# A two-layer trunk of S5 scan, retention, attention and MLPs

A Trainium2 kernel in Tile, and a series of changes to it. Each change is traced through the code, then its result is given.

The kernel streams weights in chunks by DMA; the Scalar and Vector engines split each into high and low float32r parts, and `mm3` forms a product from three matmuls into PSUM. Other work is placed in a plan by `at(tick, phase, fn)`, and each pass over a weight chunk advances one tick through `pre`, `mid` and `post`, so the plan fixes the order in which that work appears in the code. In the S5 branch, `state` fills `G` with block inputs, `s5_scan` runs the recurrence over `G` on the Vector engine, and `stage`, `mm`, `kern`, `load_m` and `local` build the outputs. Tiles of one tag share a fixed number of slots: `s1` has eight and `sc1` two in the even layer. Dependencies follow from the recorded reads and writes of each tile, taken in code order.

## The inputs

The reference program's inputs, by name, type and shape:

~~~text
x: float32 [1, 256, 2048]
ln_g: float32 [2, 2, 2048]
ln_b: float32 [2, 2, 2048]
mlp_w1: float32 [2, 2048, 8192]
mlp_w2: float32 [2, 8192, 2048]
even_w_in: float32 [1, 2048, 5120]
even_w_out: float32 [1, 2048, 2048]
s5_lambda_re: float32 [1, 2, 64, 64]
s5_lambda_im: float32 [1, 2, 64, 64]
s5_log_step: float32 [1, 2, 64]
s5_b_re: float32 [1, 2, 64, 64, 16]
s5_b_im: float32 [1, 2, 64, 64, 16]
s5_c_re: float32 [1, 2, 64, 16, 64]
s5_c_im: float32 [1, 2, 64, 16, 64]
s5_d: float32 [1, 64, 16]
s5_w_glu: float32 [1, 1024, 1024]
s5_b_glu: float32 [1, 1024]
ret_log_decay: float32 [1, 2, 4]
odd_w_in: float32 [1, 2048, 3072]
odd_w_out: float32 [1, 2048, 2048]
attn_sink: float32 [1, 16]
~~~

## The kernel

This version passes the check below. Parts that the changes do not touch are left out, as marked.

~~~python
import math
from contextlib import ExitStack
import numpy as np
import concourse.bass as bass
import concourse.bacc as bacc
import concourse.tile as tile
from concourse import mybir
from concourse.bass_utils import run_bass_kernel_spmd
F32 = mybir.dt.float32
F32R = mybir.dt.float32r
I32 = mybir.dt.int32
AF = mybir.ActivationFunctionType
ALU = mybir.AluOpType
AX = mybir.AxisListType
PSUM = bass.MemoryType.PSUM
DRAM = bass.MemoryType.DRAM
D = 2048
L = 256
FF = 8192
ALPHA = float(4.0 ** 0.25)
NG = FF // 1024
C_ID = 0
C_RC = 128
C_RS = C_RC + 256
C_DF = C_RS + 256
C_OC = C_DF + 512
C_OS = C_OC + 32
C_BAND = C_OS + 32
C_D16 = C_BAND + 512
C_END = C_D16 + 16
MAGIC = 12582912.0
# ... lines 32 to 38 left out
def unit(d, q):
    return q // 4 * 32 + d * 16 + q % 4 * 4
class Trunk:
    def __init__(self, tc, I, out):
        self.tc = tc
        self.nc = tc.nc
        self.I = I
        self.out = out
    def ps(self):
        return self.pp.tile([128, 512], F32, name="ps", tag="ps")
    def tt(self, o, a, b, op):
        self.nc.vector.tensor_tensor(o, a, b, op=op)
    def mul(self, o, a, b):
        self.tt(o, a, b, ALU.mult)
    def add(self, o, a, b):
        self.tt(o, a, b, ALU.add)
    def sub(self, o, a, b):
        self.tt(o, a, b, ALU.subtract)
    def ts(self, o, a, s1, op0, s2=None, op1=None):
        if s2 is None:
            self.nc.vector.tensor_scalar(o, a, s1, None, op0=op0)
        else:
            self.nc.vector.tensor_scalar(o, a, s1, s2, op0=op0, op1=op1)
    def stt(self, o, a, s, b, op0, op1):
        self.nc.vector.scalar_tensor_tensor(o, a, s, b, op0=op0, op1=op1)
    def split(self, hi, lo, src):
        self.nc.scalar.copy(hi, src)
        self.sub(lo, src, hi.bitcast(F32))
    def rsqrt(self, out, v, eps, w):
        ve = self.sm.tile([128, w], F32, name="rs_ve", tag="rs_ve")
        self.ts(ve, v, eps, ALU.add)
        self.nc.gpsimd.tensor_tensor(out, ve, self.mhalf[:, 0:w], op=ALU.pow)
    def load(self, dst, src):
        with self.tc.issue_after(self.last):
            self.nc.sync.dma_start(dst, src)
    def weight_order(self):
        r4, r2 = range(4), range(2)
# ... lines 76 to 79 left out
        for l in r2:
# ... lines 81 to 83 left out
            for g in range(NG + 1):
                if g < NG:
                    o += [("mlp_w1", l, n, kc) for n in (2 * g, 2 * g + 1) for kc in r4]
                if g > 0:
                    o += [("mlp_w2", l, 2 * g - 2 + kc, n) for n in r4 for kc in r2]
        return o
    OA, B0, B1, B2 = 3, 16, 22, 32
    LG, KL, LB, AH, LP = 4, 3, 3, 3, 5
    S4, AS, AT, AO = 6, 0, 6, 8
    IN0, SCAN, OUT0 = 7, 9, 17
    TD, VD, KN, LM, LO, SY, LY, BB = 3, 6, 7, 9, 16, 18, 21, 14
    ODD_OUT = [(0, 0), (0, 1), (0, 2), (1, 0), (1, 1), (1, 2), (0, 3), (1, 3), (2, 0), (2, 1), (2, 2), (2, 3)]
    def weights(self, name, *idx):
        while len(self.wready) <= self.ahead and self.wnext < len(self.worder):
            nm, *ix = self.worder[self.wnext]
            self.wnext += 1
            src = self.I[nm]
            for i in ix:
                src = src[i]
            self.wready.append(((nm, *ix), self.wload(src)))
        key, (ws, self.after) = self.wready.pop(0)
        assert key == (name, *idx), (key, name, idx)
        return ws
    def wload(self, src):
        nc = self.nc
        raw = self.wp.tile([128, 4, 512], F32, name="wraw", tag="wraw")
        self.last = nc.sync.dma_start(raw, src).ins
        res = []
        for b in range(2):
            pool = self.wpools[self.wcount % len(self.wpools)]
            self.wcount += 1
            hi = pool.tile([128, 2, 512], F32R, name="whi", tag="whi")
            lo = pool.tile([128, 2, 512], F32R, name="wlo", tag="wlo")
            src = raw[:, 2 * b:2 * b + 2, :]
            c = nc.scalar.copy(hi, src).ins
            d = nc.vector.tensor_tensor(lo, src, hi.bitcast(F32), op=ALU.subtract).ins
            res += [(hi[:, 0, :], lo[:, 0, :]), (hi[:, 1, :], lo[:, 1, :])]
        return res, (c, d)
    def mm3(self, o, a, b, first, last):
        nc = self.nc
        (ah, al), (bh, bl) = a, b
        nc.tensor.matmul(o, lhsT=ah, rhs=bh, start=first, stop=False)
        nc.tensor.matmul(o, lhsT=ah, rhs=bl, start=False, stop=False)
        nc.tensor.matmul(o, lhsT=al, rhs=bh, start=False, stop=last)
    def at(self, tick, phase, fn):
        self.plan.setdefault((tick, phase), []).append(fn)
    def run_phase(self, phase):
        with ExitStack() as st:
            for k in range(2):
                if self.OA >> k & 1 and self.after:
                    st.enter_context(self.tc.issue_after(self.after[k]))
            for fn in self.plan.pop((self.t, phase), ()):
                fn()
    def pre(self):
        self.t += 1
        self.run_phase(0)
    def mid(self):
        self.run_phase(1)
    def post(self):
        self.run_phase(2)
    def gemm_n(self, lhs, seq, nk, wsrc, evac):
        pss, done = {}, {}
        for n, kc in seq:
            ws = self.weights(*wsrc(n, kc))
            self.pre()
            if n not in pss:
                pss[n], done[n] = [self.ps(), self.ps()], 0
            for kk in range(4):
                if kk == 2:
                    self.mid()
                for m in range(2):
                    self.mm3(pss[n][m], lhs(kc * 4 + kk, m), ws[kk],
                             done[n] == 0 and kk == 0, done[n] == nk - 1 and kk == 3)
            done[n] += 1
            self.post()
            if done[n] == nk:
                for m in range(2):
                    evac(n, m, pss[n][m])
    def gemm_ms(self, lhs, ns, nk, wsrc, evac):
        ws = {}
        for m in range(2):
            for n in ns:
                ps = self.ps()
                for kc in range(nk):
                    if m == 0:
                        ws[n, kc] = self.weights(*wsrc(n, kc))
                    self.pre()
                    for kk in range(4):
                        if kk == 2:
                            self.mid()
                        self.mm3(ps, lhs(kc * 4 + kk, m), ws[n, kc][kk],
                                 kc == 0 and kk == 0, kc == nk - 1 and kk == 3)
                    self.post()
                evac(n, m, ps)
    def gemm_t(self, rhs, n, nk, wsrc, evac):
        nc = self.nc
        pss = [self.ps().rearrange("p (a b) -> p a b", a=2) for _ in range(2)]
        for kc in range(nk):
            ws = self.weights(*wsrc(n, kc))
            self.pre()
            for kk in range(4):
# ... lines 185 to 199 left out
    def new_xT(self):
        self.xh = [self.gp.tile([128, 8, 256], F32R, name="xh", tag="s8") for _ in range(2)]
        self.xl = [self.gp.tile([128, 8, 256], F32R, name="xl", tag="s8") for _ in range(2)]
    def xT_chunk(self, src, m, c):
        ps = self.ps()
        for j in range(4):
            self.nc.tensor.transpose(ps[:, j * 128:(j + 1) * 128], src[:, j * 128:(j + 1) * 128], self.ident)
        ps = ps.rearrange("p (a b) -> p a b", a=4)
        k0 = (c % 2) * 4
        t = slice(m * 128, m * 128 + 128)
        self.split(self.xh[c // 2][:, k0:k0 + 4, t], self.xl[c // 2][:, k0:k0 + 4, t], ps)
    def x_lhs(self, k, m):
        t = slice(m * 128, m * 128 + 128)
        return self.xh[k // 8][:, k % 8, t], self.xl[k // 8][:, k % 8, t]
    def x_rhs(self, k):
        return self.xh[k // 8][:, k % 8, :], self.xl[k // 8][:, k % 8, :]
    def ln_params(self, pool, tags, l, i, final=False):
        def rows():
            self.lng = pool.tile([128, D], F32, name="lng", tag=tags[0])
            self.load(self.lng, self.I["ln_g"][l, i].partition_broadcast(128))
            self.lnb = pool.tile([128, D], F32, name="lnb", tag=tags[1])
            self.load(self.lnb, self.I["ln_b"][l, i].partition_broadcast(128))
        self.ln_rows = rows
        if final:
            rows()
            return
        self.lnT = self.sm.tile([128, 2, 16], F32, name="lnT", tag="lnT")
        self.load(self.lnT, self.I["ln_T"][l, i])
    def ln_stats(self, m, c):
        if c == 0:
            self.st[m] = self.sm.tile([128, 4, 6], F32, name="st", tag="st")
        self.nc.vector.bn_stats(self.st[m][:, c, :], self.acc[:, m, c * 512:(c + 1) * 512])
    def ln_chunk(self, m, c, mv, rstd):
        nc = self.nc
        ps = self.ps()
        for j in range(4):
            k = c * 4 + j
            nc.tensor.transpose(ps[:, j * 128:(j + 1) * 128], self.acc[:, m, k * 128:(k + 1) * 128], self.ident)
        v = self.scr[0].tile([128, 4, 128], F32, name="lnv", tag=self.scr[1])
        for j in range(4):
            k = c * 4 + j
            nc.scalar.activation(v[:, j, :], ps[:, j * 128:(j + 1) * 128], AF.Identity,
                                 bias=self.lnT[:, 1, k:k + 1], scale=self.lnT[:, 0, k:k + 1])
        k0 = (c % 2) * 4
        t = slice(m * 128, m * 128 + 128)
        self.split(self.xh[c // 2][:, k0:k0 + 4, t], self.xl[c // 2][:, k0:k0 + 4, t], v)
    def ln_gain(self, m, c):
        cs = slice(c * 512, (c + 1) * 512)
        a = self.acc[:, m, cs]
        self.mul(a, a, self.lng[:, cs])
        self.add(a, a, self.lnb[:, cs])
    def ln_apply(self, m, final=False, later=0):
        nc = self.nc
        mv = self.sm.tile([128, 2], F32, name="mv", tag="mv")
        nc.vector.bn_aggr(mv, self.st[m].rearrange("p a b -> p (a b)"))
        rstd = self.sm.tile([128, 1], F32, name="rstd", tag="rstd")
        self.rsqrt(rstd, mv[:, 1:2], 1e-5, 1)
        if m == 0 and not final:
            self.at(self.t + self.LP, 0, self.ln_rows)
        for c in range(4):
            cs = slice(c * 512, (c + 1) * 512)
            a = self.acc[:, m, cs]
            if final:
                self.stt(a, a, mv[:, 0:1], self.lng[:, cs], ALU.subtract, ALU.mult)
                self.stt(a, a, rstd, self.lnb[:, cs], ALU.mult, ALU.add)
                nc.sync.dma_start(self.out[m * 128:(m + 1) * 128, cs], a)
            else:
                self.ts(a, a, mv[:, 0:1], ALU.subtract, rstd, ALU.mult)
                self.at(self.t + min(c + 2, 4), 2 if c == 3 else 0,
                        lambda c=c: self.ln_chunk(m, c, mv, rstd))
                self.at(self.t + (14 if m == 0 else 8) + c + later, 1, lambda c=c: self.ln_gain(m, c))
    def evac_acc(self, m, n, ps, alpha):
        a = self.acc[:, m, n * 512:(n + 1) * 512]
        if alpha:
            self.stt(a, a, ALPHA, ps, ALU.mult, ALU.add)
        else:
            self.add(a, ps, a)
    def mlp(self, l, hp, final):
        nc = self.nc
        def up(g):
            hh = hp.tile([128, 8, 256], F32R, name="hh", tag="hh")
            hl = hp.tile([128, 8, 256], F32R, name="hl", tag="hl")
            def sq(ps):
                r = hp.tile([128, 512], F32, name="r", tag="r")
                s = hp.tile([128, 512], F32, name="s", tag="s")
                nc.scalar.activation(r, ps, AF.Relu)
                nc.gpsimd.tensor_tensor(s, r, r, op=ALU.mult)
                return s
            def evac_t(n, t, ps):
                s = sq(ps.rearrange("p a b -> p (a b)")).rearrange("p (a b) -> p a b", a=2)
                f = (n % 2) * 4 + t * 2
                self.split(hh[:, f:f + 2, :], hl[:, f:f + 2, :], s)
            def evac_n(n, m, ps):
                s = sq(ps)
                def tr():
                    pt = self.ps()
                    for i in range(4):
                        nc.tensor.transpose(pt[:, i * 128:(i + 1) * 128], s[:, i * 128:(i + 1) * 128], self.ident)
                    t = slice(m * 128, m * 128 + 128)
                    self.split(hh[:, 0:4, t], hl[:, 0:4, t], pt.rearrange("p (a b) -> p a b", a=4))
                self.at(self.t + 2, 0, tr)
            src = lambda n, kc: ("mlp_w1", l, n, kc)
            for n in (2 * g, 2 * g + 1):
                if n == 0:
                    self.gemm_ms(self.x_lhs, [n], 4, src, evac_n)
                else:
                    self.gemm_t(self.x_rhs, n, 4, src, evac_t)
            return hh, hl
        def down(g, H):
            hh, hl = H
            last = g == NG - 1
            def lhs(k, m):
                t = slice(m * 128, m * 128 + 128)
                return hh[:, k, t], hl[:, k, t]
            def evac(n, m, ps):
                self.evac_acc(m, n, ps, g == 0)
                if last:
                    self.ln_stats(m, n)
                    if n == 3:
                        self.ln_apply(m, final, self.LG)
            src = lambda n, kc: ("mlp_w2", l, g * 2 + kc, n)
            nb = 2 if last else 4
            self.gemm_n(lhs, [(n, kc) for n in range(nb) for kc in range(2)], 2, src, evac)
            if last:
                self.gemm_ms(lhs, [2, 3], 2, src, evac)
        prev = None
        for g in range(NG):
            H = up(g)
            if prev is not None:
                down(g - 1, prev)
            prev = H
        self.ln_params(self.gp, ("s8", "s8"), l, 1, final)
        if not final:
            self.new_xT()
        down(NG - 1, prev)
    def s5_tmp(self, nm):
        i = ("ex_x", "ex_n", "ex_r", "ex_q", "ex_s", "step", "y", "em1", "mag", "th").index(nm)
        if self.tmps[i // 4] is None:
            self.tmps[i // 4] = self.ep.tile([128, 4, 64], F32, name="tmps", tag="s1")
        return self.tmps[i // 4][:, i % 4, :]
    def s5_expm1(self, x, out_e=None, out_m1=None):
        t = self.s5_tmp
        xc, n, r, q, s = t("ex_x"), t("ex_n"), t("ex_r"), t("ex_q"), t("ex_s")
# ... lines 343 to 357 left out
    def cmul(self, o, x, y, t):
        (o_r, o_i), (x_r, x_i), (y_r, y_i) = o, x, y
        self.mul(t[0], x_r, y_r)
        self.mul(t[1], x_i, y_i)
        self.sub(o_r, t[0], t[1])
        self.mul(t[0], x_r, y_i)
        self.mul(t[1], x_i, y_r)
        self.add(o_i, t[0], t[1])
    def s5_params(self):
# ... lines 367 to 369 left out
        lam = ep.tile([128, 3, 64], F32, name="lam", tag="s1")
# ... lines 371 to 402 left out
        self.pw = ep.tile([128, 3, 9, 64], F32, name="pw", tag="pw")
# ... lines 404 to 416 left out
        self.z = ep.tile([128, 2, 64], F32, name="z", tag="s1")
# ... lines 418 to 426 left out
        for base, lo, cnt in ((1, 2, 1), (2, 3, 2), (4, 5, 4)):
            tt = [ep.tile([128, cnt, 64], F32, name=f"pwt{i}", tag="s1") for i in range(2)]
# ... lines 429 to 432 left out
        self.a8 = ep.tile([128, 2, 2, 64], F32, name="a8", tag="a8")
# ... lines 434 to 440 left out
    def s5_bbar(self):
        b = self.b_in
        self.bb = bb = self.gp.tile([128, 2, 64, 16], F32, name="bb", tag="s8")
        for h in range(4):
            cs = slice(16 * h, 16 * h + 16)
            tt = [self.ep.tile([128, 16, 16], F32, name=f"bbt{i}", tag="s2") for i in range(2)]
            z = tuple(self.z[:, r, cs].unsqueeze(2).to_broadcast([128, 16, 16]) for r in range(2))
            self.cmul((bb[:, 0, cs], bb[:, 1, cs]), (b[:, 0, cs], b[:, 1, cs]), z, tt)
            yield
    def s5_pow(self, r, c0, k0, rev):
        a = self.pw[:, r, k0:k0 + 8, c0:c0 + 4]
        if rev:
            a = a[:, ::-1, :]
        return a.rearrange("p k q -> p q k").unsqueeze(3).to_broadcast([128, 4, 8, 16])
    def s5_prod(self, o, x, c0, k0, rev, conj):
        ep = self.ep
        sm = self.sm.tile([128, 4, 16], F32, name="xs", tag="xs", bufs=1)
        self.add(sm, x[:, 0], x[:, 1])
        t = [ep.tile([128, 4, 8, 16], F32, name=f"xt{i}", tag="s2") for i in range(2)]
# ... lines 460 to 468 left out
        if conj:
            self.stt(o1, o1, -1.0, f(t[1]), ALU.mult, ALU.subtract)
        else:
            self.add(o1, o1, f(t[1]))
    def s5_in(self, d, q, tick, vtick):
        nc, ep = self.nc, self.ep
        c0 = unit(d, q)
        st = {}
        def make():
            st["F"] = Fm = ep.tile([128, 2, 4, 128], F32, name="Fm", tag="s4")
            self.s5_prod(Fm, self.bb[:, :, c0:c0 + 4], c0, 1, d == 0, False)
        def trans():
            st["T"] = FT = ep.tile([128, 8, 128], F32, name="FT", tag="s4")
            for r in range(2):
                ps = self.ps()
                for i in range(4):
                    nc.tensor.transpose(ps[:, i * 128:(i + 1) * 128], st["F"][:, r, i, :], self.ident)
                nc.scalar.copy(FT[:, r * 4:r * 4 + 4, :], ps.rearrange("p (a b) -> p a b", a=4))
        def state():
            V = self.ps()
            for r in range(2):
                for i in range(4):
                    g = (q * 4 + i) * 2
                    j = r * 4 + i
                    nc.tensor.matmul(V[:, j * 64:(j + 1) * 64], lhsT=st["T"][:, j, :],
                                     rhs=self.U[:, g:g + 2, :].rearrange("p a b -> p (a b)"), start=True, stop=True)
            V = V.rearrange("p (r i g j) -> p r i g j", r=2, i=4, g=2)
            for h in range(2):
                src = V[h * 64:(h + 1) * 64, :, :, h, :]
                if d == 1:
                    src = src[:, :, :, ::-1]
                nc.scalar.copy(self.G[h * 64:(h + 1) * 64, :, c0:c0 + 4, :], src)
        self.at(tick, 0, make)
        self.at(tick + self.TD // 3, self.TD % 3, trans)
        self.at(tick + self.VD // 3, self.VD % 3, state)
    def s5_scan(self, half, j0, j1):
        ep = self.ep
        ps = slice(32 * half, 32 * half + 32)
        a8 = self.a8[:, :, :, ps]
        G = self.G[:, :, ps, :]
        for j in range(j0, j1):
            t = ep.tile([128, 2, 2, 32], F32, name="sc1", tag="sc1")
            p = G[:, :, :, j - 1].unsqueeze(2).to_broadcast([128, 2, 2, 32])
            self.mul(t, p, a8)
            for x in range(2):
                self.add(G[:, :, :, j], G[:, :, :, j], t[:, x])
    def s5_out(self, q, tick):
        nc, ep = self.nc, self.ep
        st = {"E": [None, None], "c": [None, None]}
        def load_c(d):
            st["c"][d] = c = ep.tile([128, 2, 4, 16], F32, name="c", tag="s1")
            self.load(c, self.I["s5_c"][:, :, unit(d, q):unit(d, q) + 4])
        def make(d):
            c0 = unit(d, q)
            st["E"][d] = Em = ep.tile([128, 2, 4, 128], F32, name="Em", tag="s4")
            self.s5_prod(Em, st["c"][d], c0, 0, d == 1, True)
        def stage(d):
            c0 = unit(d, q)
            S = self.stg[d]
            for h in range(2):
                hs = slice(h * 64, (h + 1) * 64)
                kb = (0 if d == 0 else 64) + 16 * h
                nc.scalar.copy(S[hs, :, :, kb:kb + 16], self.bb[hs, :, c0:c0 + 4])
                yb = (32 if d == 0 else 0) + 32 * h
                if d == 0:
                    nc.scalar.copy(S[hs, :, :, yb + 1:yb + 32], self.G[hs, :, c0:c0 + 4, 0:31])
                else:
                    nc.scalar.copy(S[hs, :, :, yb:yb + 31], self.G[hs, :, c0:c0 + 4, 30::-1])
        def mm(d):
            if d == 0:
                st["YK"] = self.ps()
            YK, S = st["YK"], self.stg[d]
            for i in range(4):
                for r in range(2):
                    w = 128 if d == 0 and r == 0 else 96
                    nc.tensor.matmul(YK[:, i * 128 + 32 * d:i * 128 + 32 * d + w],
                                     lhsT=st["E"][d][:, r, i, :], rhs=S[:, r, i, 0:w],
                                     start=(d == 0 and i == 0 and r == 0),
                                     stop=(d == 1 and i == 3 and r == 1))
            if d == 1:
                YK = YK.rearrange("p (i x) -> p i x", i=4)
                st["KT"] = KT = ep.tile([128, 2, 4, 32], F32, name="KT", tag="s1")
                for e in range(2):
                    nc.scalar.copy(KT[:, e], YK[:, :, 96 * e:96 * e + 32])
                st["y1"] = y1 = ep.tile([128, 4, 64], F32, name="y1", tag="s1")
                nc.scalar.copy(y1, YK[:, :, 32:96])
        def kern():
            kt = self.ps()
            for d in range(2):
                nc.tensor.transpose(kt[:, d * 128:(d + 1) * 128],
                                    st["KT"][:, d].rearrange("p a b -> p (a b)"), self.ident)
            kc = ep.tile([128, 240], F32, name="kc", tag="s1")
            nc.scalar.copy(kc[:, 0:128], kt[:, 128:256])
            nc.scalar.copy(kc[:, 128:240], kt[:, 16:128])
            mid = kc[:, 112:128]
            self.add(mid, kt[:, 0:16], mid)
            self.stt(mid, self.d16, self.s5d[:, q:q + 1], mid, ALU.mult, ALU.add)
            st["kd"] = kd = self.dp.tile([128, 240], F32, name="kd", tag="kd", bufs=3)
            nc.gpsimd.dma_start(kd, kc)
        def load_m():
            st["M"] = Mt = ep.tile([128, 8, 128], F32, name="Mt", tag="s4")
            kv = st["kd"].rearrange("(g c) x -> c g x", g=8)
            for s in range(8):
                nc.gpsimd.dma_start(Mt[16 * s:16 * s + 16], kv[:, :, (7 - s) * 16:(7 - s) * 16 + 128])
        def local():
            yl = self.ps()
            for g in range(8):
                nc.tensor.matmul(yl[:, g * 32:(g + 1) * 32], lhsT=st["M"][:, g, :], rhs=self.U[:, q * 8 + g, :],
                                 start=True, stop=True)
            yv = ep.tile([128, 256], F32, name="yv", tag="s1")
            self.add(yv, yl[:, 0:256], st["y1"].rearrange("p a b -> p (a b)"))
            nc.scalar.activation(yv, yv, AF.Gelu_apprx_tanh)
            st["yv"] = yv
        def store_y():
            yv = st["yv"]
            st["yd"] = yd = self.dp.tile([128, 256], F32, name="yd", tag="yd", bufs=3)
            ydv = yd.rearrange("(g c) (t j) -> t c g j", g=8, t=8)
            for t in range(8):
                nc.sync.dma_start(ydv[t], yv[16 * t:16 * t + 16].rearrange("p (g j) -> p g j", g=8))
        def load_y():
            if q == 0:
                self.yg = self.gp.tile([128, 8, 256], F32, name="yg", tag="s8")
            nc.gpsimd.dma_start(self.yg[:, q, :], st["yd"])
        for d in range(2):
            self.at(tick + d - 1, 0, lambda d=d: load_c(d))
            self.at(tick + d, 0, lambda d=d: (make(d), stage(d)))
            self.at(tick + d, 2, lambda d=d: mm(d))
        for d, fn in ((self.KN, kern), (self.LM, load_m), (self.LO, local), (self.SY, store_y), (self.LY, load_y)):
            self.at(tick + d // 3, d % 3, fn)
    def s5_load_u(self, half):
        nc = self.nc
        if half == 0:
            self.U = self.gp.tile([128, 64, 32], F32, name="U", tag="s8")
        uv = self.u_dr[half].rearrange("(g c) (s j) -> s c g j", c=16, s=8)
        for s in range(8):
            nc.sync.dma_start(self.U[16 * s:16 * s + 16, 32 * half:32 * half + 32, :], uv[s])
    def s5_plan(self, t0):
        nc, ep = self.nc, self.ep
        def start():
            self.G = self.gp.tile([128, 2, 64, 32], F32, name="G", tag="s16")
            self.stg = []
            for d in range(2):
                S = ep.tile([128, 2, 4, 128 - 32 * d], F32, name=f"stg{d}", tag=f"stg{d}")
                nc.gpsimd.memset(S, 0.0)
                self.stg.append(S)
        self.at(t0, 0, start)
        i = 0
        for half in range(2):
            for d in range(2):
                for q in range(4 * half, 4 * half + 4):
                    self.s5_in(d, q, t0 + i, t0 + i + 1)
                    i += 1
        for half in range(2):
            a = t0 + 8 * half + self.SCAN
            for k in range(8):
                self.at(a + k, 0, lambda half=half, k=k: self.s5_scan(half, max(1, 4 * k), 4 * k + 4))
        e0 = t0 + self.OUT0
        for q in range(8):
            self.s5_out(q, e0 + 2 * q)
    def glu_in(self, c):
        if c == 0:
            self.yh = self.gp.tile([128, 8, 256], F32R, name="yh", tag="s8")
            self.yl = self.gp.tile([128, 8, 256], F32R, name="yl", tag="s8")
        cs = slice(2 * c, 2 * c + 2)
        self.split(self.yh[:, cs, :], self.yl[:, cs, :], self.yg[:, cs, :])
    def glu(self):
        nc, ep, gp = self.nc, self.ep, self.gp
        self.sh = gp.tile([128, 8, 256], F32R, name="sh", tag="s8")
        self.sl = gp.tile([128, 8, 256], F32R, name="sl", tag="s8")
        def evac(n, t, ps):
            f = n * 4 + t * 2
            sg = ep.tile([128, 2, 256], F32, name="sg", tag="s2")
            p = ep.tile([128, 2, 256], F32, name="sp", tag="s2")
            for i in range(2):
                nc.scalar.activation(sg[:, i, :], ps[:, i, :], AF.Sigmoid, bias=self.bglu[:, f + i:f + i + 1])
                self.mul(p[:, i, :].rearrange("p (j t) -> p t j", t=8),
                         sg[:, i, :].rearrange("p (t j) -> p t j", t=8),
                         self.yg[:, f + i, :].rearrange("p (t j) -> p t j", t=8))
            self.split(self.sh[:, f:f + 2, :], self.sl[:, f:f + 2, :], p)
# ... lines 648 to 650 left out
    def ret_rot(self, ps, m, dst, scale):
# ... lines 652 to 655 left out
        t1 = ep.tile([128, 512], F32, name="rt1", tag="s2")
        t2 = ep.tile([128, 512], F32, name="rt2", tag="s2")
# ... lines 658 to 660 left out
        o = ep.tile([128, 512], F32, name="ro", tag="s2")
        self.sub(v(o)[:, :, 0, :], v(t1)[:, :, 0, :], v(t2)[:, :, 1, :])
        self.add(v(o)[:, :, 1, :], v(t1)[:, :, 1, :], v(t2)[:, :, 0, :])
        def tr():
            pt = self.ps()
            for i in range(4):
                nc.tensor.transpose(pt[:, i * 128:(i + 1) * 128], o[:, i * 128:(i + 1) * 128], self.ident)
            nc.scalar.mul(dst[:, :, m * 128:(m + 1) * 128], pt.rearrange("p (a b) -> p a b", a=4), scale)
        self.at(self.t + 1, 1 + m, tr)
    def ret_scores(self, hp, h, st):
# ... lines 671 to 673 left out
        dt = ep.tile([128, 512], F32, name="dt", tag="s2")
        d2 = ep.tile([128, 512], F32, name="d2", tag="s2")
# ... lines 676 to 684 left out
        st["P", h] = P = ep.tile([128, 2, 256], F32, name="P", tag="s2")
        self.mul(P, ps, dt.rearrange("p (a b) -> p a b", a=2))
    def ret_out(self, h, st):
# ... lines 688 to 694 left out
        mv = self.sm.tile([128, 2, 2], F32, name="hmv", tag="hmv")
        for m in range(2):
            s6 = self.sm.tile([128, 6], F32, name="hst", tag="hst")
            nc.vector.bn_stats(s6, o[:, m, :])
            nc.vector.bn_aggr(mv[:, m, :], s6)
        rstd = self.sm.tile([128, 2], F32, name="hrstd", tag="hrstd")
# ... lines 701 to 705 left out
    def ret_T(self, m, st):
        ps = self.ps()
        for i in range(4):
            self.nc.tensor.transpose(ps[:, i * 128:(i + 1) * 128], st["r"][:, m, i * 128:(i + 1) * 128], self.ident)
        t = slice(m * 128, m * 128 + 128)
        self.split(st["T"][:, 0, :, t], st["T"][:, 1, :, t], ps.rearrange("p (a b) -> p a b", a=4))
    def even(self):
        nc, I, at = self.nc, self.I, self.at
        with ExitStack() as st:
            ep = self.ep = Slab(st.enter_context(self.tc.tile_pool(name="even", bufs=1)),
                                {"s4": 9, "s2": 7, "s1": 8, "sc1": 2})
            dp = self.dp = st.enter_context(self.tc.tile_pool(name="evdram", bufs=1, space=DRAM))
            self.tmps = [None] * 3
            cst = I["cst"]
            small = {}
            self.new_xT()
            xs = {}
            def load_x(c):
                xs[c] = x = ep.tile([128, 2, 512], F32, name="x0", tag="s4")
                self.last = nc.sync.dma_start(
                    x, I["x"][:, c * 512:(c + 1) * 512].rearrange("(m p) f -> p m f", m=2)).ins
            def trans_x(c):
                for m in range(2):
                    self.xT_chunk(xs[c][:, m, :], m, c)
            def load_small():
                for nm, sz, src in (("s5d", 8, I["s5_d"]), ("bglu", 8, I["b_glu"]),
# ... lines 732 to 735 left out
                    small[nm] = ep.tile([128, sz], F32, name=nm, tag=nm)
# ... lines 737 to 739 left out
                lneg = ep.tile([128, 8], F32, name="lneg", tag="lneg")
# ... lines 741 to 743 left out
                self.lneg = lneg
            load_x(0)
            trans_x(0)
            for c in range(1, 4):
                at(c - 1, 0, lambda c=c: load_x(c))
                at(c - 1, 2, lambda c=c: trans_x(c))
            par = self.s5_params()
            for i in range(6):
                at(i, 1, lambda: next(par, None))
            def load_b():
                self.b_in = self.gp.tile([128, 2, 64, 16], F32, name="b", tag="s8")
                self.load(self.b_in, I["s5_b"])
            at(self.LB, 0, load_b)
            at(3, 0, load_small)
            bbar = self.s5_bbar()
            at(self.BB // 3, self.BB % 3, lambda: [None for _ in par])
            for h in range(4):
                d = (self.B0, self.B1, self.B2, self.B2 + 12)[h]
                at(d // 3, d % 3, lambda: next(bbar))
            self.u_dr = [dp.tile([512, 256], F32, name=f"u_dr{i}", tag=f"u_dr{i}") for i in range(2)]
            def evac_u(n, t, ps):
                u = ep.tile([128, 2, 8, 32], F32, name="u", tag="s2")
                for i in range(2):
                    nc.scalar.copy(u[:, i], ps[:, i, :].rearrange("p (j s) -> p s j", s=8))
                nc.gpsimd.dma_start(self.u_dr[n][t * 256:t * 256 + 256].rearrange("(i p) x -> p i x", i=2),
                                   u.rearrange("p i s j -> p i (s j)"))
            for half in range(2):
                at(4 + 4 * half, 0, lambda half=half: self.s5_load_u(half))
            self.s5_plan(self.IN0)
            for n in range(2):
                self.gemm_t(self.x_rhs, n, 4, lambda n, kc: ("even_w_in", n, kc), evac_u)
            rs = []
            for hp in range(2):
                R = {}
                rs.append(R)
                R["q"] = ep.tile([128, 4, 256], F32, name="qT", tag="s4")
                R["k"] = ep.tile([128, 4, 256], F32, name="kT", tag="s4")
                R["v"] = ep.tile([128, 2, 512], F32, name="v", tag="s4")
                R["g"] = ep.tile([128, 2, 512], F32, name="gt", tag="s4")
# ... lines 783 to 787 left out
                def alloc(R=R):
                    R["r"] = ep.tile([128, 2, 512], F32, name="rt", tag="s4")
                    R["T"] = self.gp.tile([128, 2, 4, 256], F32R, name="rr", tag="s8")
# ... lines 791 to 800 left out
            def load_xr():
                for m in range(2):
                    x = self.gp.tile([128, D], F32, name="xr", tag="s8")
                    self.load(x, I["x"][m * 128:(m + 1) * 128, :])
                    xr.append(x)
            at(self.t + 1, 0, load_xr)
            def r_lhs(k, m):
                t = slice(m * 128, m * 128 + 128)
                T = rs[k // 4 - 2]["T"]
                return T[:, 0, k % 4, t], T[:, 1, k % 4, t]
            def evac(n, m, ps):
                a = xr[m][:, n * 512:(n + 1) * 512]
                self.stt(a, a, ALPHA, ps, ALU.mult, ALU.add)
# ... lines 814 to 823 left out
    def even_out(self, xr, hp):
        self.acc = self.gp.tile([128, 2, D], F32, name="acc", tag="s16")
        self.ln_params(hp, ("hh", "hl"), 0, 0)
        self.new_xT()
        def lhs(k, m):
            t = slice(m * 128, m * 128 + 128)
            return self.sh[:, k, t], self.sl[:, k, t]
        def evac(n, m, ps):
            cs = slice(n * 512, (n + 1) * 512)
            self.add(self.acc[:, m, cs], ps, xr[m][:, cs])
            self.ln_stats(m, n)
            if n == 3:
                self.ln_apply(m)
# ... lines 837 to 839 left out
    def odd_rot(self, ps, m, o):
# ... lines 841 to 843 left out
        t1 = ep.tile([128, 4, 32], F32, name="ot1", tag="s05")
        t2 = ep.tile([128, 4, 32], F32, name="ot2", tag="s05")
# ... lines 846 to 853 left out
    def odd_T(self, ps, m, dst, later=0):
        ep = self.ep
        o = ep.tile([128, 4, 128], F32, name="oro", tag="s2")
        self.odd_rot(ps, m, o)
        def tr():
            pt = self.ps()
            for i in range(4):
                self.nc.tensor.transpose(pt[:, i * 128:(i + 1) * 128], o[:, i, :], self.ident)
            t = slice(m * 128, m * 128 + 128)
            self.split(dst[0][:, :, t], dst[1][:, :, t], pt.rearrange("p (a b) -> p a b", a=4))
        self.at(self.t + 1 + later, m, tr)
    def odd_att(self, g, m, qT, kT, v, om, tick):
# ... lines 866 to 868 left out
        def scores():
            st["s"] = sc = ep.tile([128, 4, 256], F32, name="sc", tag="s4")
# ... lines 871 to 876 left out
            nm = sm.tile([128, 4], F32, name="nm", tag="nm")
# ... lines 878 to 880 left out
            es = sm.tile([128, 4], F32, name="es", tag="es")
            self.sub(es, sk, nm)
            self.ts(nm, nm, -1.0, ALU.mult)
            den = sm.tile([128, 4], F32, name="den", tag="den")
# ... lines 885 to 891 left out
        def trans():
            st["p"] = pT = [ep.tile([128, 2, 512], F32R, name=f"pT{i}", tag="s4") for i in range(2)]
            for jt in range(2):
                ps = self.ps()
                for i in range(4):
                    nc.tensor.transpose(ps[:, i * 128:(i + 1) * 128], st["s"][:, i, jt * 128:(jt + 1) * 128], self.ident)
                self.split(pT[0][:, jt, :], pT[1][:, jt, :], ps)
        def outp():
            ps = self.ps()
            for jt in range(2):
                self.mm3(ps, [x[:, jt, g * 128:(g + 1) * 128] for x in v], [x[:, jt, :] for x in st["p"]],
                         jt == 0, jt == 1)
            self.split(om[:, 0, :, ms], om[:, 1, :, ms], ps.rearrange("p (a b) -> p a b", a=4))
        for d, fn in ((self.AS, scores), (self.AT, trans), (self.AO, outp)):
            self.at(tick + d // 3, d % 3, fn)
    def odd(self):
        nc, I = self.nc, self.I
        mix = []
        with ExitStack() as st:
            ep = self.ep = Slab(st.enter_context(self.tc.tile_pool(name="odd", bufs=1)),
                                {"s4": self.S4, "s2": 3, "s05": 4})
            self.scr = (ep, "s2")
            kT = [ep.tile([128, 4, 256], F32R, name=f"kT{i}", tag=f"kT{i}") for i in range(2)]
            src = lambda n, kc: ("odd_w_in", n, kc)
            def consts():
                oc = ep.tile([128, 64], F32, name="oc", tag="oc")
                self.load(oc, I["cst"][:, C_OC:C_OC + 64])
                self.oc = oc.rearrange("p (a b c) -> p a b c", a=2, b=2)
                self.band = ep.tile([128, 2, 256], F32, name="band", tag="band")
                self.load(self.band.rearrange("p a b -> p (a b)"), I["cst"][:, C_BAND:C_BAND + 512])
                self.sink = ep.tile([128, 16], F32, name="sink", tag="sink")
                self.load(self.sink, I["attn_sink"].partition_broadcast(128))
# ... lines 924 to 926 left out
            v = self.gp.tile([128, 2, 2, 512], F32R, name="v", tag="s8")
            v = [v[:, 0], v[:, 1]]
            self.gemm_n(self.x_lhs, k4(5), 4, src, lambda n, m, ps: self.split(v[0][:, m, :], v[1][:, m, :], ps))
            for g in range(4):
                qT = [ep.tile([128, 4, 256], F32R, name=f"qT{i}", tag="s4") for i in range(2)]
# ... lines 932 to 934 left out
                def alloc(om=om):
                    om[0] = self.gp.tile([128, 2, 4, 256], F32R, name="om", tag="s8")
# ... lines 937 to 941 left out
    def odd_out(self, mix, hp):
        def lhs(k, m):
            t = slice(m * 128, m * 128 + 128)
            om = mix[k // 4][0]
            return om[:, 0, k % 4, t], om[:, 1, k % 4, t]
        def evac(n, m, ps):
            self.evac_acc(m, n, ps, True)
            self.ln_stats(m, n)
            if n == 3:
                self.ln_apply(m)
# ... lines 952 to 958 left out
    def run(self):
# ... lines 960 to 965 left out
        with ExitStack() as st:
            e = st.enter_context
            cp = e(tc.tile_pool(name="const", bufs=1))
            self.sm = e(tc.tile_pool(name="small", bufs=2))
            self.wp = e(tc.tile_pool(name="wraw", bufs=2))
            wa = e(tc.tile_pool(name="wa", bufs=4))
            self.wpools = [wa]
            self.wcount = 0
            self.gp = Slab(e(tc.tile_pool(name="glob", bufs=1)), {"s8": 8, "s16": 1})
            self.pp = e(tc.tile_pool(name="pp", bufs=8, space=PSUM))
            self.ident = cp.tile([128, 128], F32, name="ident")
            nc.sync.dma_start(self.ident, self.I["cst"][:, C_ID:C_ID + 128])
            self.mhalf = cp.tile([128, 2], F32, name="mhalf")
            nc.vector.memset(self.mhalf, -0.5)
            xr = self.even()
            self.wpools.append(e(tc.tile_pool(name="wb", bufs=4)))
            self.ahead = self.AH
            with tc.tile_pool(name="mlp0", bufs=2) as hp:
# ... lines 984 to 987 left out
            with tc.tile_pool(name="mlp1", bufs=2) as hp:
# ... lines 989 to 991 left out
class Slab:
    def __init__(self, pool, bufs):
        self.pool, self.bufs = pool, bufs
    def tile(self, shape, dtype, name, tag, bufs=None):
        return self.pool.tile(shape, dtype, name=name, tag=tag, bufs=bufs or self.bufs.get(tag, 1))
def const_table():
# ... lines 998 to 1000 left out
    pos = np.arange(L, dtype=f)
    def cs(half, theta):
        inv = (f(1.0) / (f(theta) ** (np.arange(half, dtype=f) / f(half)))).astype(f)
        ang = (pos[:, None] * inv[None, :]).astype(f)
        return np.cos(ang).astype(f), np.sin(ang).astype(f)
    def lay(a):
        return a.reshape(2, 128, -1).transpose(1, 0, 2).reshape(128, -1)
# ... lines 1008 to 1018 left out
    cst[:, C_D16:C_D16 + 16] = np.tile(np.eye(16, dtype=f), (8, 1))
    return cst
def chunks(w):
    K, N = w.shape
    return np.ascontiguousarray(w.reshape(K // 512, 4, 128, N // 512, 512).transpose(3, 0, 2, 1, 4))
def lay_out(a):
    def gp(v):
        r = v.reshape(2, 2, 16, 2, 64, *v.shape[3:])
        r = np.moveaxis(r, (3, 4, 1), (0, 1, 2))
        return r.reshape(128, 64, *v.shape[3:])
# ... lines 1029 to 1053 left out
def kernel(**inputs):
    arrays = lay_out({k: np.asarray(v) for k, v in inputs.items()})
    nc = bacc.Bacc("TRN2", target_bir_lowering=False, num_devices=1)
    I = {k: nc.dram_tensor(f"in_{k}_dram", v.shape, mybir.dt.from_np(v.dtype), kind="ExternalInput").ap()
         for k, v in arrays.items()}
    out = nc.dram_tensor("out_0_dram", (L, D), F32, kind="ExternalOutput").ap()
    with tile.TileContext(nc) as tc:
        Trunk(tc, I, out).run()
    r = run_bass_kernel_spmd(nc, [{f"in_{k}_dram": v for k, v in arrays.items()}], core_ids=[0])
    return r.results[0]["out_0_dram"].reshape(1, L, D)
~~~

## The check

Each version is built for the chip and then run in the instruction-level simulator with its race detector on. The run must end, and the outputs must be finite and agree with the reference within bounds. A version can fail by a data race (a PSUM bank conflict among them), a semaphore race, a deadlock, NaN or inf, wrong values, a read of memory that it has not written, or a refusal by the build. The simulator fills memory that was never written with NaN and refuses most reads of bytes that still belong to an earlier tile. Tile gives a tile its slot at its first write; tiles of one tag take their slots in the order in which the code first writes them, while other ready work may be reordered; a deadlock over slots is found when the kernel is built.

## Change 1, to the kernel above

~~~diff
--- before.py
+++ after.py
@@ -90,8 +90,8 @@
     OA, B0, B1, B2 = 3, 16, 22, 32
     LG, KL, LB, AH, LP = 4, 3, 3, 3, 5
     S4, AS, AT, AO = 6, 0, 6, 8
-    IN0, SCAN, OUT0 = 7, 9, 17
-    TD, VD, KN, LM, LO, SY, LY, BB = 3, 6, 7, 9, 16, 18, 21, 14
+    IN0, SCAN, OUT0 = 7, 28, 17
+    TD, VD, WD, KN, LM, LO, TO, SY, LY, BB = 3, 6, 7, 7, 9, 15, 16, 18, 21, 14
     ODD_OUT = [(0, 0), (0, 1), (0, 2), (1, 0), (1, 1), (1, 2), (0, 3), (1, 3), (2, 0), (2, 1), (2, 2), (2, 3)]
     def weights(self, name, *idx):
         while len(self.wready) <= self.ahead and self.wnext < len(self.worder):
@@ -485,19 +485,24 @@
                     nc.tensor.transpose(ps[:, i * 128:(i + 1) * 128], st["F"][:, r, i, :], self.ident)
                 nc.scalar.copy(FT[:, r * 4:r * 4 + 4, :], ps.rearrange("p (a b) -> p a b", a=4))
         def state():
-            V = self.ps()
+            ps = self.ps()
+            V = ps[:, 0:256].rearrange("p (r h n) -> p r h n", r=2, h=2)
+            FT = st["T"].rearrange("p (r i) x -> p r i x", r=2)
+            for h in range(2):
+                for i in range(4):
+                    nc.tensor.matmul(V[32 * i:32 * i + 32, :, h, :],
+                                     lhsT=self.U[:, (q * 4 + i) * 2 + h, :],
+                                     rhs=FT[:, :, i, h * 64:(h + 1) * 64], start=True, stop=True)
+            st["V"] = Vs = ep.tile([128, 2, 2, 64], F32, name="Vs", tag="s1")
+            nc.scalar.copy(Vs.rearrange("p r h n -> p (r h n)"), ps[:, 0:256])
+        def turn():
+            ps = self.ps()
             for r in range(2):
-                for i in range(4):
-                    g = (q * 4 + i) * 2
-                    j = r * 4 + i
-                    nc.tensor.matmul(V[:, j * 64:(j + 1) * 64], lhsT=st["T"][:, j, :],
-                                     rhs=self.U[:, g:g + 2, :].rearrange("p a b -> p (a b)"), start=True, stop=True)
-            V = V.rearrange("p (r i g j) -> p r i g j", r=2, i=4, g=2)
-            for h in range(2):
-                src = V[h * 64:(h + 1) * 64, :, :, h, :]
-                if d == 1:
-                    src = src[:, :, :, ::-1]
-                nc.scalar.copy(self.G[h * 64:(h + 1) * 64, :, c0:c0 + 4, :], src)
+                nc.tensor.transpose(ps[:, r * 128:(r + 1) * 128], st["V"][:, r].rearrange("p h n -> p (h n)"), self.ident)
+            src = ps[:, 0:256].rearrange("p (r i j) -> p r i j", r=2, i=4)
+            if d == 1:
+                src = src[:, :, :, ::-1]
+            nc.scalar.copy(self.G[:, :, c0:c0 + 4, :], src)
         self.at(tick, 0, make)
         self.at(tick + self.TD // 3, self.TD % 3, trans)
         self.at(tick + self.VD // 3, self.VD % 3, state)
@@ -619,9 +624,9 @@
                     self.s5_in(d, q, t0 + i, t0 + i + 1)
                     i += 1
         for half in range(2):
-            a = t0 + 8 * half + self.SCAN
+            a = t0 + 8 * half + self.SCAN // 3
             for k in range(8):
-                self.at(a + k, 0, lambda half=half, k=k: self.s5_scan(half, max(1, 4 * k), 4 * k + 4))
+                self.at(a + k, self.SCAN % 3, lambda half=half, k=k: self.s5_scan(half, max(1, 4 * k), 4 * k + 4))
         e0 = t0 + self.OUT0
         for q in range(8):
             self.s5_out(q, e0 + 2 * q)
~~~

The change makes `state` multiply with `U` as the stationary operand and copy the result to a new `s1` tile `Vs`, defines `turn` to transpose `Vs` into `G`, moves `local` one phase earlier and counts `SCAN` in phases. Two things are to be checked: whether the `s1` slots free up in time for `Vs`, and whether every part of `G` that `s5_scan` reads is written before it.

`"s1": 8` gives the tag eight slots. A `Vs` has one access that is traced, the Scalar engine's copy in `state`; the other use of `st["V"]` is in the body of `turn`. The first `Vs` comes at tick 9, after the call at `BB` = 14 has drained `s5_params` in tick 4, with `z` still held for `s5_bbar`. Each `Vs` gives its slot back when its copy ends, so the slots suffice.

`turn` is local to `s5_in`, whose `self.at` lines name `make`, `trans` and `state`. `WD` is set and not used there, so `turn` never enters the plan. The diff takes the copies into `self.G` out of `state`, and `start` creates `G` without filling it.

With `t0` = 7, the first scan stands at tick 7 + 28 // 3 = 16, phase 28 % 3 = 1. For j = 1, `self.mul(t, p, a8)` reads `G[:, :, :, j - 1]`, step 0 of units 0 to 31. The scan's own `self.add` into `G` comes after that read, so the Vector engine reads bytes that were never written.

Verdict: it reads memory that it has not written, or goes out of bounds.

Result: the version read memory that it had not written, or went out of bounds.

~~~text
RuntimeError: Attempt to read data for sbuf tensor G_743 (id: 88) accessed memory that's uninitialized
~~~

## Change 2, to the kernel above

~~~diff
--- before.py
+++ after.py
@@ -90,8 +90,8 @@
     OA, B0, B1, B2 = 3, 16, 22, 32
     LG, KL, LB, AH, LP = 4, 3, 3, 3, 5
     S4, AS, AT, AO = 6, 0, 6, 8
-    IN0, SCAN, OUT0 = 7, 9, 17
-    TD, VD, KN, LM, LO, SY, LY, BB = 3, 6, 7, 9, 16, 18, 21, 14
+    IN0, SCAN, OUT0 = 7, 28, 17
+    TD, VD, WD, KN, LM, LO, TO, SY, LY, BB = 3, 6, 7, 7, 9, 16, 17, 19, 21, 14
     ODD_OUT = [(0, 0), (0, 1), (0, 2), (1, 0), (1, 1), (1, 2), (0, 3), (1, 3), (2, 0), (2, 1), (2, 2), (2, 3)]
     def weights(self, name, *idx):
         while len(self.wready) <= self.ahead and self.wnext < len(self.worder):
@@ -107,7 +107,8 @@
     def wload(self, src):
         nc = self.nc
         raw = self.wp.tile([128, 4, 512], F32, name="wraw", tag="wraw")
-        self.last = nc.sync.dma_start(raw, src).ins
+        for part in ((slice(0, 2), slice(2, 4)) if self.wnext == 1 else (slice(0, 4),)):
+            self.last = nc.sync.dma_start(raw[:, part], src[:, part]).ins
         res = []
         for b in range(2):
             pool = self.wpools[self.wcount % len(self.wpools)]
@@ -485,22 +486,28 @@
                     nc.tensor.transpose(ps[:, i * 128:(i + 1) * 128], st["F"][:, r, i, :], self.ident)
                 nc.scalar.copy(FT[:, r * 4:r * 4 + 4, :], ps.rearrange("p (a b) -> p a b", a=4))
         def state():
-            V = self.ps()
+            ps = self.ps()
+            V = ps[:, 0:256].rearrange("p (r h n) -> p r h n", r=2, h=2)
+            FT = st["T"].rearrange("p (r i) x -> p r i x", r=2)
+            for h in range(2):
+                for i in range(4):
+                    nc.tensor.matmul(V[32 * i:32 * i + 32, :, h, :],
+                                     lhsT=self.U[:, (q * 4 + i) * 2 + h, :],
+                                     rhs=FT[:, :, i, h * 64:(h + 1) * 64], start=True, stop=True)
+            st["V"] = Vs = ep.tile([128, 2, 2, 64], F32, name="Vs", tag="s1")
+            nc.scalar.copy(Vs.rearrange("p r h n -> p (r h n)"), ps[:, 0:256])
+        def turn():
+            ps = self.ps()
             for r in range(2):
-                for i in range(4):
-                    g = (q * 4 + i) * 2
-                    j = r * 4 + i
-                    nc.tensor.matmul(V[:, j * 64:(j + 1) * 64], lhsT=st["T"][:, j, :],
-                                     rhs=self.U[:, g:g + 2, :].rearrange("p a b -> p (a b)"), start=True, stop=True)
-            V = V.rearrange("p (r i g j) -> p r i g j", r=2, i=4, g=2)
-            for h in range(2):
-                src = V[h * 64:(h + 1) * 64, :, :, h, :]
-                if d == 1:
-                    src = src[:, :, :, ::-1]
-                nc.scalar.copy(self.G[h * 64:(h + 1) * 64, :, c0:c0 + 4, :], src)
+                nc.tensor.transpose(ps[:, r * 128:(r + 1) * 128], st["V"][:, r].rearrange("p h n -> p (h n)"), self.ident)
+            src = ps[:, 0:256].rearrange("p (r i j) -> p r i j", r=2, i=4)
+            if d == 1:
+                src = src[:, :, :, ::-1]
+            nc.scalar.copy(self.G[:, :, c0:c0 + 4, :], src)
         self.at(tick, 0, make)
         self.at(tick + self.TD // 3, self.TD % 3, trans)
         self.at(tick + self.VD // 3, self.VD % 3, state)
+        self.at(tick + self.WD // 3, self.WD % 3, turn)
     def s5_scan(self, half, j0, j1):
         ep = self.ep
         ps = slice(32 * half, 32 * half + 32)
@@ -573,8 +580,15 @@
         def local():
             yl = self.ps()
             for g in range(8):
-                nc.tensor.matmul(yl[:, g * 32:(g + 1) * 32], lhsT=st["M"][:, g, :], rhs=self.U[:, q * 8 + g, :],
-                                 start=True, stop=True)
+                a, i = g // 4, g % 4
+                nc.tensor.matmul(yl[32 * i:32 * i + 32, a * 128:(a + 1) * 128], lhsT=self.U[:, q * 8 + g, :],
+                                 rhs=st["M"][:, g, :], start=True, stop=True)
+            st["yl"] = ys = ep.tile([128, 256], F32, name="ys", tag="s1")
+            nc.scalar.copy(ys, yl[:, 0:256])
+        def total():
+            yl = self.ps()
+            for a in range(2):
+                nc.tensor.transpose(yl[:, a * 128:(a + 1) * 128], st["yl"][:, a * 128:(a + 1) * 128], self.ident)
             yv = ep.tile([128, 256], F32, name="yv", tag="s1")
             self.add(yv, yl[:, 0:256], st["y1"].rearrange("p a b -> p (a b)"))
             nc.scalar.activation(yv, yv, AF.Gelu_apprx_tanh)
@@ -593,7 +607,7 @@
             self.at(tick + d - 1, 0, lambda d=d: load_c(d))
             self.at(tick + d, 0, lambda d=d: (make(d), stage(d)))
             self.at(tick + d, 2, lambda d=d: mm(d))
-        for d, fn in ((self.KN, kern), (self.LM, load_m), (self.LO, local), (self.SY, store_y), (self.LY, load_y)):
+        for d, fn in ((self.KN, kern), (self.LM, load_m), (self.LO, local), (self.TO, total), (self.SY, store_y), (self.LY, load_y)):
             self.at(tick + d // 3, d % 3, fn)
     def s5_load_u(self, half):
         nc = self.nc
@@ -619,9 +633,9 @@
                     self.s5_in(d, q, t0 + i, t0 + i + 1)
                     i += 1
         for half in range(2):
-            a = t0 + 8 * half + self.SCAN
+            a = t0 + 8 * half + self.SCAN // 3
             for k in range(8):
-                self.at(a + k, 0, lambda half=half, k=k: self.s5_scan(half, max(1, 4 * k), 4 * k + 4))
+                self.at(a + k, self.SCAN % 3, lambda half=half, k=k: self.s5_scan(half, max(1, 4 * k), 4 * k + 4))
         e0 = t0 + self.OUT0
         for q in range(8):
             self.s5_out(q, e0 + 2 * q)
~~~

The change swaps the matmul operands in `state` and `local`, adds `turn` and `total` to transpose their results back, retimes the scan and output steps, and splits the first weight load in two. Two things are to be checked: whether each `turn` writes its part of `G` before `s5_scan` reads it, and whether the eight `s1` slots cover the added `Vs` and `ys` tiles without a deadlock.

`WD` = 7 places the `turn` of step i at tick `t0` + i + 2, phase 1, one phase after its `state`. With `t0` = 7, half 0 turns at ticks 9 to 16 and half 1 at 17 to 24. `SCAN` = 28 starts the scans at ticks 16 and 24, phase 1. `s5_plan` registers every `s5_in` before any scan and `at` appends, so in that shared phase the last `turn` runs first. Each `turn` fills four units; eight fill the 32 units that the half's scan reads.

`Vs` is written in phase 0 and read in phase 1 of one tick, up to tick 24; the first `y1` comes at tick 25. With T = 24 + 2q, `ys` lives from phase 1 to phase 2 of tick T + 5. There `total` has two `y1`, `ys`, one `c` and its own `yv` live: five. `mm(1)` of q + 2 follows with `yv`, `c`, `KT` and two `y1`: five. Each first write finds one of eight slots through releases that hang on earlier code only, so no circle closes.

Verdict: it passes the check.

Result: the version passed the check.

## Change 3, on top of change 2

~~~diff
--- before.py
+++ after.py
@@ -91,7 +91,7 @@
     LG, KL, LB, AH, LP = 4, 3, 3, 3, 5
     S4, AS, AT, AO = 6, 0, 6, 8
     IN0, SCAN, OUT0 = 7, 28, 17
-    TD, VD, WD, KN, LM, LO, TO, SY, LY, BB = 3, 6, 7, 7, 9, 16, 17, 19, 21, 14
+    TD, VD, WD, KN, LM, LO, TO, SY, LY, BB = 3, 6, 7, 7, 9, 15, 16, 18, 21, 14
     ODD_OUT = [(0, 0), (0, 1), (0, 2), (1, 0), (1, 1), (1, 2), (0, 3), (1, 3), (2, 0), (2, 1), (2, 2), (2, 3)]
     def weights(self, name, *idx):
         while len(self.wready) <= self.ahead and self.wnext < len(self.worder):
@@ -107,8 +107,7 @@
     def wload(self, src):
         nc = self.nc
         raw = self.wp.tile([128, 4, 512], F32, name="wraw", tag="wraw")
-        for part in ((slice(0, 2), slice(2, 4)) if self.wnext == 1 else (slice(0, 4),)):
-            self.last = nc.sync.dma_start(raw[:, part], src[:, part]).ins
+        self.last = nc.sync.dma_start(raw, src).ins
         res = []
         for b in range(2):
             pool = self.wpools[self.wcount % len(self.wpools)]
~~~

The change runs `local`, `total` and `store_y` one phase earlier each and loads the first weight chunk with one DMA again. Two things are to be checked: whether `M`, `ys` and `yv` are each still written in code order before `local`, `total` and `store_y` read them, and whether the new order of first writes in `s1` lets its eight slots rotate without a deadlock.

For output q let T = 24 + 2q. `LM` = 9 runs `load_m` at tick T + 3, phase 0, where eight DMAs of 16 partitions fill `Mt`. `LO` = 15 runs `local` at T + 5, phase 0: it reads `st["M"]` and writes `ys`. `TO` = 16 runs `total` in phase 1: it transposes both halves of `ys`, adds `y1` from `mm(1)` at T + 1, and writes `yv`. `SY` = 18 stores `yv` at T + 6, phase 0. Each buffer is written before its reader in code order.

In `local` the live `s1` tiles are two `y1`, one `c` and `ys`: four. In `total` they are two `y1`, `ys`, `c` and `yv`: five. `mm(1)` of q + 2, in phase 2, has `yv`, `c`, one older `y1`, `KT` and its new `y1`: five. `store_y` ends `yv`; `kern` of q + 2 then has two `y1`, `KT`, `c` and `kc`: five. Eight slots cover this, and every release depends on earlier code, so the rotation cannot lock. The single DMA fills all of `raw` before its copies.

Verdict: it passes the check.

Result: the version passed the check.

## Change 4, on top of change 3

~~~diff
--- before.py
+++ after.py
@@ -90,7 +90,7 @@
     OA, B0, B1, B2 = 3, 16, 22, 32
     LG, KL, LB, AH, LP = 4, 3, 3, 3, 5
     S4, AS, AT, AO = 6, 0, 6, 8
-    IN0, SCAN, OUT0 = 7, 28, 17
+    IN0, SCAN, OUT0 = 7, 9, 17
     TD, VD, WD, KN, LM, LO, TO, SY, LY, BB = 3, 6, 7, 7, 9, 15, 16, 18, 21, 14
     ODD_OUT = [(0, 0), (0, 1), (0, 2), (1, 0), (1, 1), (1, 2), (0, 3), (1, 3), (2, 0), (2, 1), (2, 2), (2, 3)]
     def weights(self, name, *idx):
~~~

The change sets `SCAN` from 28 to 9, a value that `s5_plan` divides by three into a tick and a phase. Two things are to be checked: whether every `turn` of a half has written its columns of `G` before the first `s5_scan` of that half reads them, and whether the `sc1` tiles still rotate without a deadlock at the new ticks.

`s5_plan` computes `a = t0 + 8 * half + self.SCAN // 3`, so 9 puts the first scan of half 0 at tick `t0` + 3, phase 9 % 3 = 0. The eight turns of that half stand at tick `t0` + i + 2, phase 1, for i = 0 to 7, that is `t0` + 2 to `t0` + 9. Ahead of the scan lies only the turn of i = 0, with d = 0 and q = 0; `unit(0, 0)` is 0, so units 0 to 3 are filled. `s5_scan(0, 1, 4)` works on units 0 to 31, and for j = 1 its `self.mul(t, p, a8)` reads step 0 of all of them. Units 4 to 31, 28 of the 32, are still unwritten.

`"sc1": 2` gives two slots. Each `t` is written by one multiply and read by the two adds after it, all earlier in the code than the next `t`, so the tag rotates at any tick. The fault is the early read of `G`. On a chip the later turns would also overwrite units that the scan had already advanced.

Verdict: it reads memory that it has not written, or goes out of bounds.

Result: the version read memory that it had not written, or went out of bounds.

~~~text
RuntimeError: Attempt to read data for sbuf tensor G_743 (id: 88) accessed memory that's partially uninitialized
~~~

## Change 5, on top of change 2

~~~diff
--- before.py
+++ after.py
@@ -87,6 +87,7 @@
                 if g > 0:
                     o += [("mlp_w2", l, 2 * g - 2 + kc, n) for n in r4 for kc in r2]
         return o
+    P0, LS, XT = 1, 3, 2
     OA, B0, B1, B2 = 3, 16, 22, 32
     LG, KL, LB, AH, LP = 4, 3, 3, 3, 5
     S4, AS, AT, AO = 6, 0, 6, 8
@@ -94,16 +95,18 @@
     TD, VD, WD, KN, LM, LO, TO, SY, LY, BB = 3, 6, 7, 7, 9, 16, 17, 19, 21, 14
     ODD_OUT = [(0, 0), (0, 1), (0, 2), (1, 0), (1, 1), (1, 2), (0, 3), (1, 3), (2, 0), (2, 1), (2, 2), (2, 3)]
     def weights(self, name, *idx):
-        while len(self.wready) <= self.ahead and self.wnext < len(self.worder):
+        self.fetch(self.ahead)
+        key, (ws, self.after) = self.wready.pop(0)
+        assert key == (name, *idx), (key, name, idx)
+        return ws
+    def fetch(self, ahead):
+        while len(self.wready) <= ahead and self.wnext < len(self.worder):
             nm, *ix = self.worder[self.wnext]
             self.wnext += 1
             src = self.I[nm]
             for i in ix:
                 src = src[i]
             self.wready.append(((nm, *ix), self.wload(src)))
-        key, (ws, self.after) = self.wready.pop(0)
-        assert key == (name, *idx), (key, name, idx)
-        return ws
     def wload(self, src):
         nc = self.nc
         raw = self.wp.tile([128, 4, 512], F32, name="wraw", tag="wraw")
@@ -507,7 +510,6 @@
         self.at(tick, 0, make)
         self.at(tick + self.TD // 3, self.TD % 3, trans)
         self.at(tick + self.VD // 3, self.VD % 3, state)
-        self.at(tick + self.WD // 3, self.WD % 3, turn)
     def s5_scan(self, half, j0, j1):
         ep = self.ep
         ps = slice(32 * half, 32 * half + 32)
@@ -736,8 +738,9 @@
             xs = {}
             def load_x(c):
                 xs[c] = x = ep.tile([128, 2, 512], F32, name="x0", tag="s4")
-                self.last = nc.sync.dma_start(
-                    x, I["x"][:, c * 512:(c + 1) * 512].rearrange("(m p) f -> p m f", m=2)).ins
+                src = I["x"][:, c * 512:(c + 1) * 512].rearrange("(m p) f -> p m f", m=2)
+                for m in ((slice(0, 1), slice(1, 2)) if c == 0 else (slice(0, 2),)):
+                    self.last = nc.sync.dma_start(x[:, m], src[:, m]).ins
             def trans_x(c):
                 for m in range(2):
                     self.xT_chunk(xs[c][:, m, :], m, c)
@@ -758,17 +761,21 @@
                 self.lneg = lneg
             load_x(0)
             trans_x(0)
+            self.fetch(0)
+            load_x(1)
             for c in range(1, 4):
-                at(c - 1, 0, lambda c=c: load_x(c))
-                at(c - 1, 2, lambda c=c: trans_x(c))
+                if c > 1:
+                    at(c - 2, 0, lambda c=c: load_x(c))
+                at(c - 1, self.XT, lambda c=c: trans_x(c))
             par = self.s5_params()
             for i in range(6):
-                at(i, 1, lambda: next(par, None))
+                d = self.P0 + 3 * i
+                at(d // 3, d % 3, lambda: next(par, None))
             def load_b():
                 self.b_in = self.gp.tile([128, 2, 64, 16], F32, name="b", tag="s8")
                 self.load(self.b_in, I["s5_b"])
             at(self.LB, 0, load_b)
-            at(3, 0, load_small)
+            at(self.LS, 0, load_small)
             bbar = self.s5_bbar()
             at(self.BB // 3, self.BB % 3, lambda: [None for _ in par])
             for h in range(4):
~~~

The change moves weight prefetching into `fetch`, calls `fetch(0)` ahead of the first matmul loop, splits the first `x` load in two and moves the later ones one tick earlier, names some start-up ticks and phases as constants, and drops the `self.at` line for `turn`. Two things are to be checked: whether the early `fetch(0)` and `load_x(1)` keep weight order and slot rotation intact, and whether `G` is written everywhere that `s5_scan` and `stage` read it.

`fetch` holds the loading loop, and `weights` calls it with `self.ahead` before `pop(0)`. `fetch(0)` stops once `wready` holds one chunk, and the first `weights` tops it up to `self.ahead` + 1 from `wnext`, so chunks still follow `worder`. `load_x(1)` precedes tick 0, `load_x(2)` falls at tick 0, phase 0, and `trans_x(1)` at tick 0, phase 2. At most two `x0` tiles are live in the nine `s4` slots. Order and rotation hold.

`s5_in` now plans `make`, `trans` and `state`. `state` leaves its product in `Vs`, and the copy into `self.G` is in `turn`, a local function that no longer has a place in the plan. `start` creates `G` without filling it. The first scan runs at tick 7 + 28 // 3 = 16, phase 1, with j = 1, and `self.mul(t, p, a8)` reads `G[:, :, :, 0]` for units 0 to 31. That read precedes the scan's own `self.add` into `G`, and `stage` comes only at tick 24, so the Vector engine meets unwritten bytes in the scan.

Verdict: it reads memory that it has not written, or goes out of bounds.

Result: the version read memory that it had not written, or went out of bounds.

~~~text
RuntimeError: Attempt to read data for sbuf tensor G_745 (id: 88) accessed memory that's uninitialized
~~~
